# A change to a kernel

A Trainium2 kernel in raw Bass. Each change is traced through the code before it is run; then its result is given, and at the end why.

## The inputs

From the reference program:

~~~python
D_MODEL = 1024
BATCH = 1
SEQ = 512
DEPTH = 2
CHUNK = 64
MIX_WIDTH = D_MODEL
ATT_HEADS = 8
ATT_HEAD_DIM = 64
ATT_WIDTH = ATT_HEADS * ATT_HEAD_DIM
LEFT_CHUNKS = 8
BAND = (LEFT_CHUNKS + 1) * CHUNK
REL_CLIP = 256
RET_HEADS = 4
RET_HEAD_DIM = 128
RET_WIDTH = RET_HEADS * RET_HEAD_DIM
SPLIT_WIDTHS = (ATT_WIDTH, ATT_WIDTH, ATT_WIDTH, ATT_WIDTH,
                RET_WIDTH, RET_WIDTH, RET_WIDTH, RET_WIDTH)
IN_WIDTH = sum(SPLIT_WIDTHS)
EPS = 1e-6
ROPE_BASE = 10000.0
NEG_INF = -1e30
DEPTH_2 = 1
D_MIX = D_MODEL
N_MIXERS = 4
GROUP_W = D_MIX // N_MIXERS
HEAD_DIM = 64
N_HEADS_GROUP = GROUP_W // HEAD_DIM
QK_SCALE = HEAD_DIM ** -0.5
POOL_WINDOWS = (2, 4, 8, 16)
POOL_CH = GROUP_W // len(POOL_WINDOWS)
MAX_WINDOW = 16
RWKV_DECAY_LORA = 64
RWKV_A_LORA = 64
RWKV_GATE_LORA = 128
RWKV_COLS = 3 * GROUP_W + RWKV_DECAY_LORA + RWKV_A_LORA + RWKV_GATE_LORA
RWKV_GN_EPS = 64e-5
GLA_GATE_LORA = 16
GLA_GATE_TAU = 16.0
GLA_COLS = 4 * GROUP_W + GLA_GATE_LORA
def setup_inputs(seed=0):
    out = dict(first_inputs(seed))
    for name, value in second_inputs(seed + 1).items():
        if name != "x":
            out[name + "_2"] = value
    return out
def setup_inputs(seed=0):
    import zlib
    import numpy as np
    out = dict(_drawn_inputs(seed))
    spreads = {}
    factors = {'rel_bias': 6.771,
     'pool_b_2': 8.0,
     'rwkv_w2_2': 2.879,
     'rwkv_k_k_2': 15.825,
     'rwkv_ln_w_2': 2.683,
     'rwkv_ln_b_2': 29.314}
    for name, (base, spread) in spreads.items():
        noise = np.random.default_rng([zlib.crc32(name.encode()), seed]).standard_normal(out[name].shape)
        drawn = base * np.exp(spread * noise) if base else spread * noise
        out[name] = __import__('jax').numpy.asarray(drawn.astype(out[name].dtype))
    for name, factor in factors.items():
        out[name] = (out[name] * factor).astype(out[name].dtype)
    return out
~~~

## The kernel

This version passes the check below. Parts that the changes do not touch are left out, as marked.

~~~python
import itertools
import math
from contextlib import ExitStack
import concourse.bass as bass
import numpy as np
from concourse import mybir
F32 = mybir.dt.float32
F32R = mybir.dt.float32r
I32 = mybir.dt.int32
ALU = mybir.AluOpType
ACT = mybir.ActivationFunctionType
AX_X = mybir.AxisListType.X
P = 128
# ... lines 14 to 16 left out
TT = SEQ // P
CHUNK = 64
# ... lines 19 to 26 left out
G = 256
# ... lines 28 to 32 left out
ORDER = (32, 16, 8, 4, 2, 1, 64, 128, 256)
HALF_E = math.exp(-0.5)
# ... lines 35 to 38 left out
FFN_NORM, MIX_NORM, LAST_NORM = (2, 4), 3, 6
# ... lines 40 to 43 left out
TIME_BEFORE = {1: 0, 2: 1, MIX_NORM: 2, 4: MIX_NORM, LAST_NORM: 4}
ATT_STEPS = [(j, q) for j in range(ATT_HEADS // 2) for q in range(TT)]
# ... lines 46 to 59 left out
MIXER = {"same_head": (0, 128), "before": (128, 64), "upto": (192, 64), "pairs": (256, 7 * 128),
         "pairs_ts": (1152, 64), "restart": (1216, 512), "chunk_pairs": (1728, 6 * 64), "chunk_ident": (2112, 64)}
N_MIXER = 2176
SHARED_BY = {}
for _sem, _names in (
# ... lines 65 to 71 stand in the diff
        ("inverse by S", "Pm,Gv,W1")):
    SHARED_BY.update((_name, _sem) for _name in _names.split(","))
class Signals:
    def __init__(self, nc, ctx, known):
        self.nc, self.ctx, self.known = nc, ctx, known
        self.sems, self.count, self.at, self.bank = {}, {}, {}, {}
    def sem(self, name):
        if self.known is None:
            name = "counting"
        if name not in self.sems:
            self.sems[name] = self.ctx.enter_context(self.nc.semaphore(name.replace(" ", "_")))
# ... lines 83 to 86 left out
    def of(self, name, *key):
        if self.known is None:
            return self.sem(name), 1
        name, value = self.known[(name, *key)]
        return self.sem(name), value
class Engine:
    def __init__(self, e, signals):
        self.e, self.signals, self.last, self.seen = e, signals, None, {}
    def up(self, name, *key, by=1):
        s, sem = self.signals, SHARED_BY.get(name, name)
        s.count[sem] = s.count.get(sem, 0) + by
        s.at[(name, *key)] = self.last = (sem, s.count[sem])
        return s.sem(sem), by
    def mark(self, name, *key):
        if self.last:
            self.signals.at[(name, *key)] = self.last
    def before(self):
        return self.signals.sem(self.last[0]), self.last[1]
    def wait_ge(self, sem, value):
        if value > self.seen.get(sem.name, 0):
            self.seen[sem.name] = value
            self.e.wait_ge(sem, value)
# ... lines 109 to 133 left out
        self.nc, self.names, self.at, self.end = nc, names, -(-at // 32) * 32, end
    def room(self, name, *shape, dt=F32):
        self.names[name] = self.names.get(name, 0) + 1
        size = -(-int(np.prod(shape)) * 4 // 32) * 32
# ... lines 138 to 142 left out
class Memory:
# ... lines 144 to 155 left out
        self.ones = stay.room("ones", P)
# ... lines 157 to 160 left out
        self.small = stay.room("small", 256)
# ... lines 162 to 166 left out
        self.squares = {}
# ... lines 168 to 171 left out
        self.banks = [ctx.enter_context(nc.psum_tensor(f"bank{i}", [P, 512], F32)) for i in range(BANKS)]
# ... lines 173 to 175 left out
        for norm, at in ((FFN_NORM[0], self.gates_at), (FFN_NORM[1], self.scores_at)):
# ... lines 177 to 198 left out
        m.inverse = r.room("inverse", SEQ)
# ... lines 200 to 214 left out
    def mixers(self, region, rotary_at, xg_at, phase_at, end):
# ... lines 216 to 219 left out
        m.lora = r.room("lora", 2, G)
        m.gla_w2 = r.room("gla_w2", G)
        m.pool_w = r.room("pool_w", 2, 64)
# ... lines 223 to 228 stand in the diff
            kq, c2 = r.room(f"kq_{name}", 2, 2, SEQ), r.room(f"c_{name}", 2, SEQ)
            k2, q2 = kq[:, 0], kq[:, 1]
            m.operands[name] = (q2, k2, c2, r.room(f"v_{name}", TT, 512))
            if name == "hgrn":
# ... lines 233 to 236 left out
        m.near = r.room("near", 4, TT * P)
# ... lines 238 to 245 left out
        m.mixed = r.room("mixed", 8, SEQ)
        m.shifted = r.room("shifted", 2, SEQ)
        r = region(xg_at, phase_at)
        m.kkE, m.rE, m.bI, m.kI = (r.room(n, 2, SEQ) for n in ("kkE", "rE", "bI", "kI"))
# ... lines 250 to 252 left out
        m.sigma, m.cum, m.a_gate, m.tmp = (r.room(n, 2, SEQ) for n in ("sigma", "cum", "a_gate", "tmp"))
        m.eB = region(rotary_at, xg_at).room("eB", 2, SEQ)
# ... lines 255 to 258 left out
        m.M_rk, m.M_rb = (r.room(n, 4, TT * P)[:, :, 0:TT * CHUNK] for n in ("M_rk", "M_rb"))
        m.W2T = r.room("W2T", TT, 2, P)
        y_at = r.at
        m.Pm, m.A_ak = (r.room(n, k, TT * P)[:, :, 0:TT * CHUNK] for n, k in (("Pm", 4), ("A_ak", 2)))
        m.Gv = r.room("Gv", 4, TT * 64)
        r = region(factors_at, kept_at)
        m.X, m.XT, m.AT = (r.room(n, 4, TT * P)[:, :, 0:TT * CHUNK] for n in ("X", "XT", "AT"))
# ... lines 266 to 276 left out
        at, n = COLS[name]
        return self.cols[:, at:at + n]
    def col(self, name, i, rows=slice(0, P)):
        if name == GAINS[MID_NORM]:
            return self.mid_gain[:, i:i + 1]
        at = COLS[name][0] + i
        return self.cols[rows, at:at + 1]
    def table(self, name):
        at, n = MIXER[name]
        return self.mix.mixer[:, at:at + n]
# ... lines 287 to 297 left out
def flat(ap):
    return ap.rearrange("p a b -> p (a b)")
def tiles(ap):
    return ap.rearrange("p (a b) -> p a b", b=P)
def chunks(ap):
    return ap.rearrange("p (a b) -> p a b", b=CHUNK)
# ... lines 304 to 309 left out
def over_tiles(ap, n=TT):
    return ap.unsqueeze(1).to_broadcast([P, n, ap.shape[-1]])
def halves(ap, m, right, dims="p (n c) -> p n c"):
    v = ap.rearrange(dims, c=2 * m) if "t" not in dims else ap.rearrange(dims, t=TT, c=2 * m)
    at = slice(m, 2 * m) if right else slice(0, m)
# ... lines 315 to 324 left out
def blk(i):
    return slice(i * P, (i + 1) * P)
def heads(ap):
    return ap.rearrange("p (h d) -> p h d", d=64)
# ... lines 329 to 336 left out
def tensor_engine(e, s, mem, units):
    p, of, bank = Engine(e, s), s.of, s.bank
    banks, x = mem.banks, mem.x
    emptied, held, turn, used = [None] * BANKS, set(), [0], [0]
    def take(key, freed_by):
        i = turn[0] % BANKS
        while i in held:
            turn[0] += 1
            i = turn[0] % BANKS
        turn[0] += 1
        if emptied[i]:
            p.wait_ge(*of(*emptied[i]))
        bank[key], emptied[i] = i, freed_by
        return i
# ... lines 351 to 356 left out
    def group(out, pairs, *signal):
        for n, (lhsT, rhs) in enumerate(pairs):
            made = e.matmul(out, lhsT, rhs, start=n == 0, stop=n == len(pairs) - 1)
        if signal:
            made.then_inc(*p.up(*signal))
    def transposes(i, blocks, *signal):
        for n, in_ in enumerate(blocks):
            made = e.transpose(banks[i][:, blk(n)], in_, mem.ident)
        made.then_inc(*p.up(*signal))
# ... lines 366 to 378 left out
        for _ in range(n_units):
# ... lines 380 to 457 left out
        for k, (made, squares) in enumerate(sums):
# ... lines 459 to 489 left out
    def layer(n):
# ... lines 491 to 501 left out
        for _ in token_major("rv", n, 1, n):
# ... lines 503 to 528 left out
        for _ in beside:
# ... lines 530 to 595 left out
        for _ in filling:
            pass
        out = {}
        for step, (g, half, pair) in enumerate(OUT_STEPS):
# ... lines 600 to 606 left out
            for f in two:
                for key in range(4):
                    c = blk((f % 2) * 4 + key)
                    p.wait_ge(*(of("ret low", n, TT - 1) if half else of("att low", n, key)))
# ... lines 611 to 629 left out
        for what, f in order[first:AHEAD]:
# ... lines 631 to 634 left out
        for what, f in order[AHEAD + 1:]:
# ... lines 636 to 639 left out
    def keep_busy(n):
        i = take(("unread", turn[0]), None)
        for _ in range(n):
            e.matmul(banks[i][:, :], mem.ones, mem.inv_rms, start=True, stop=True)
    def warm():
        i = take(("unread", turn[0]), None)
        p.wait_ge(*of("unread ones"))
        for _ in range(6):
            e.matmul(banks[i][:, :], mem.ones, mem.cos, start=True, stop=True)
    def mixers():
# ... lines 650 to 662 left out
        def linear_attention(name, fill):
            q2, k2, c2, v2 = m.operands[name]
            fill(0)
            p.wait_ge(*of("decay summed", name, 1))
            for two in HEAD_PAIRS:
                out = [take(("near", name, h), ("near", name, h)) for h in two]
                for t in range(TT):
                    for h, i in zip(two, out):
                        r, g = head_tile(h)
                        made = e.matmul(banks[i][:, blk(t)], k2[r, g, blk(t)], q2[r, g, blk(t)], start=True, stop=True)
                        if t == TT - 1:
                            made.then_inc(*p.up("near product", name, h))
            def scores(n):
                size, x2 = ORDER[n], m.E2[n % 2]
                p.wait_ge(*of("factors", name, n))
# ... lines 678 to 700 left out
                                    made.then_inc(*p.up("pairs", name, n, h))
                p.mark("factors read", name, n)
            for n in range(len(ORDER)):
# ... lines 704 to 714 stand in the diff
                p.wait_ge(*of("near done", name))
                p.wait_ge(*of("far", name, last - 1 + half, 3))
                p.wait_ge(*of(landed("v", 3), name, 3))
                for t in (2 * half, 2 * half + 1):
                    for h in HEADS:
                        v_cols = slice(h * 64, (h + 1) * 64)
                        products = [(m.near[:, near_slot(h), blk(t)], v2[:, t, v_cols])]
# ... lines 722 to 733 left out
        def gla_steps():
            projected("gla a", 0, "gla a landed")
            yield
            for f in range(2):
                i = take(("gla gate", f), ("gla sized", f))
                p.wait_ge(*of("gla a landed"))
# ... lines 740 to 753 left out
        linear_attention("hgrn", fill_hgrn)
        def rwkv_steps():
            for f in range(8):
# ... lines 757 to 763 stand in the diff
                    p.wait_ge(*of("rwkv tanh"))
                    group(banks[i][:, :], [(m.lora[r, 0, blk(f)], m.mixed[r, 6, :])], what + " in", f)
            i = take(("key norm",), ("key floored",))
            p.wait_ge(*of("key squares"))
# ... lines 768 to 774 stand in the diff
                p.wait_ge(*of("rwkv sigmoid"))
# ... lines 776 to 787 stand in the diff
            if n < 2:
                next(values_g)
                next(projections)
            elif n < 6:
# ... lines 792 to 798 left out
        linear_attention("gla", fill_gla)
        for _ in operand_prep:
            pass
        p.mark("TensorE at", "inverse")
        inverse(m)
# ... lines 804 to 813 stand in the diff
                        r, f = head_tile(h)
                        at = slice(P * t + CHUNK * c, P * t + CHUNK * c + CHUNK)
                        made = e.matmul(banks[i][rows_of(c), in_chunk(t)], left[r, f, at], right[r, f, at],
                                        start=True, stop=True)
                        if t == TT - 1 and c:
                            made.then_inc(*p.up(what + " product", h))
# ... lines 820 to 823 left out
                    made = e.matmul(out(banks[i], t, c), left(t, c), right(t, c), start=True, stop=True)
            made.then_inc(*p.up(*key))
        def chunk_of(ap):
# ... lines 827 to 836 stand in the diff
                      "bonus in")
        bonus = take(("bonus",), ("bonus",))
        held.add(bonus)
        for two in HEAD_PAIRS:
            gram("AT", two, m.bI, m.kkE)
# ... lines 842 to 851 left out
        def side_products():
            for two in HEAD_PAIRS:
                gram("A_ak", two, m.kI, m.kkE)
                yield
                for h in two:
                    v_cols = slice(G + h * 64, G + (h + 1) * 64)
                    p.wait_ge(*of("A_ak", h))
# ... lines 859 to 867 left out
        for size in (2, 4, 8, 16, 32):
            half_of = lambda ap, right, size=size: lambda t, c: halves(ap[rows_of(c), in_chunk(t)], size, right)
            compact = lambda b, t, c, size=size: b[rows_of(c), t * 32:(t + 1) * 32].rearrange("p (n c) -> p n c", c=size)
            def product(h):
                p.wait_ge(*of("below", size, h))
                p.wait_ge(*of("X made", size, h))
                per_chunk(("Pm product", size, h), ("Pm", size, h), chunk_of(m.CT[:, h % 2, :]),
                          chunk_of(m.X[:, h, :]), whole)
            def updates(h):
                p.wait_ge(*of("Pm", size, h))
                p.wait_ge(*of("XT made", size, h))
# ... lines 879 to 893 left out
        for _ in side:
            pass
        for two in HEAD_PAIRS:
            for h in two:
                p.wait_ge(*of("Gv", h))
                p.wait_ge(*of("XT made", 64, h))
# ... lines 900 to 978 left out
        for _ in filler:
# ... lines 980 to 1008 left out
def vector_engine(e, s, mem, units):
    v, of, x = Engine(e, s), s.of, mem.x
    done, used = [0], [0]
    def bank(*key):
        return mem.banks[s.bank[key]]
    def tt(out, a, b, op, *signal):
        v.wait_ge(*v.before())
        e.tensor_tensor(out, a, b, op).then_inc(*v.up(*signal))
    def ts(out, a, s1, s2, op0, op1, *signal):
        v.wait_ge(*v.before())
        e.tensor_scalar(out, a, s1, s2, op0, op1).then_inc(*v.up(*signal))
    def stt(out, a, scalar, b, op0, op1, *signal):
        v.wait_ge(*v.before())
        e.scalar_tensor_tensor(out=out, in0=a, scalar=scalar, in1=b, op0=op0, op1=op1).then_inc(*v.up(*signal))
# ... lines 1023 to 1028 left out
    def scan(out, data, *signal):
        v.wait_ge(*v.before())
        e.tensor_tensor_scan(out, mem.table("restart"), data, 0.0, ALU.mult, ALU.add).then_inc(*v.up(*signal))
# ... lines 1032 to 1035 left out
    STEP = ("VectorE step",)
# ... lines 1037 to 1050 left out
        for _ in range(n):
# ... lines 1052 to 1089 left out
        n, (inv_mid, squares, inv_ffn) = MID_NORM, (mem.mid_roots[:, k, :] for k in range(3))
# ... lines 1091 to 1129 left out
    def layer(n):
        m, small = mem.layers[n], mem.small
# ... lines 1132 to 1171 left out
        for _ in product("rv", 1):
# ... lines 1173 to 1189 left out
        for _ in beside:
# ... lines 1191 to 1216 left out
        def scores(j, q):
            keys = (q + 1) * P
            if not (j or q):
                v.wait_ge(*of("ret values", n, RET_HEADS - 1))
            for k in range(2):
# ... lines 1222 to 1224 left out
                if 4 * j + q >= 2:
                    before = ATT_STEPS[4 * j + q - 2]
# ... lines 1227 to 1252 left out
        for _ in filling:
# ... lines 1254 to 1269 left out
        for step, (g, half, pair) in enumerate(OUT_STEPS):
# ... lines 1271 to 1313 left out
    def mixers():
        m, n, small = mem.mix, MIX_NORM, mem.small
# ... lines 1316 to 1324 left out
        def linear_attention(name, fill, mix):
# ... lines 1326 to 1331 left out
            def logs(n):
# ... lines 1333 to 1341 left out
                if n >= 2:
                    v.wait_ge(*of("factors read", name, n - 2))
                elif name == "gla":
                    v.wait_ge(*of("factors read", "hgrn", len(ORDER) - 1 - n))
# ... lines 1346 to 1350 left out
            def factors(n):
                exps, k_and_q = by_halves(flat(m.E2[n % 2]), flat(k2), flat(q2), ORDER[n])
# ... lines 1353 to 1357 left out
            for h in HEADS:
                v.wait_ge(*of("near product", name, h))
                tt(tiles(m.near[:, near_slot(h), :]), tiles(bank("near", name, h)[:, :]), over_tiles(mem.ident), ALU.mult,
                   "near", name, h)
            def scores(n):
# ... lines 1363 to 1365 left out
                for k in range(2):
                    data = bank("pairs", name, n, k)[:, :].rearrange("p (t n c) -> p t n c", t=2 * TT, c=size)
                    near = flat(m.near[:, 2 * k:2 * k + 2, :]).rearrange("p (t n c) -> p t n c", t=2 * TT, c=2 * size)
                    v.wait_ge(*of("pairs", name, n, k))
                    v.wait_ge(*v.before())
                    e.copy_predicated(near[:, :, :, size:], mem.pair_mask(size, 2 * TT).bitcast(I32),
                                      data).then_inc(*v.up("pairs taken", name, n, k))
            for n in range(len(ORDER)):
                mix(n)
                if n + 1 < len(ORDER):
# ... lines 1376 to 1385 stand in the diff
                squares = groups_of(flat(k2 if name == "hgrn" else mem.square), G)
                v.wait_ge(*of("mixed landed", name, 1))
                tt(squares, y, y, ALU.mult, *STEP)
                width = G if name == "hgrn" else 64
                n_norms = TT * G // width
# ... lines 1391 to 1401 stand in the diff
                use()
                yield
        lb, e_lb, keep_lb = small[:, 160:162], small[:, 162:164], small[:, 164:166]
        logits = mem.cols[:, COLS["lb_logits"][0]:COLS["lb_logits"][0] + 2]
        tt(e_lb, logits, logits, ALU.subtract, "lb centred")
# ... lines 1407 to 1411 left out
        q2, k2, c2, _ = m.operands["hgrn"]
        low = m.E2[0]
        for f in range(2):
            use()
            v.wait_ge(*of("hgrn q", f))
            tt(q2[:, f, :], bank("hgrn q", f)[:, :], mem.inv_rms, ALU.mult, "hgrn q landed", f)
            use()
            v.wait_ge(*of("hgrn k", f))
            tt(k2[:, f, :], bank("hgrn k", f)[:, :], mem.inv_rms, ALU.mult, "hgrn k landed", f)
            v.wait_ge(*of("hgrn silu", f))
            v.wait_ge(*of("hgrn sigmoid", f))
# ... lines 1423 to 1427 left out
        v.wait_ge(*of("hgrn logs"))
        tt(c2, c2, low, ALU.add, *STEP)
        def gla_steps():
            q2, k2, c2, v2 = m.operands["gla"]
            use()
            v.wait_ge(*of("gla a", 0))
            tt(m.ga[0:16, :], bank("gla a", 0)[0:16, :], mem.inv_rms[0:16, :], ALU.mult, "gla a landed")
            yield
            for f in range(2):
                v.wait_ge(*of("gla gate", f))
                ts(c2[:, f, :], bank("gla gate", f)[:, :], mem.col("gla_b", f), 0.0, ALU.add, ALU.min, "gla low", f)
            for f in range(2):
                use()
                v.wait_ge(*of("gla q", f))
# ... lines 1442 to 1444 left out
                v.wait_ge(*of("gla k", f))
                tt(k2[:, f, :], bank("gla k", f)[:, :], mem.inv_rms, ALU.mult, "gla k landed", f)
                if f:
                    v.wait_ge(*of("gla logs"))
                    tt(flat(c2), flat(c2), flat(v2[:, 0:2, :]), ALU.subtract, *STEP)
                yield
        values_h, others, values_g = value_steps("hgrn"), gla_steps(), value_steps("gla")
# ... lines 1452 to 1457 left out
        finish_hgrn = linear_attention("hgrn", fill_hgrn, lambda n: None)
        mu = mem.cols[:, COLS["rwkv_mu"][0]:COLS["rwkv_mu"][0] + 8]
        ts(small[:, 100:108], mu, -1.0, 1.0, ALU.mult, ALU.add, "kept")
        def rwkv_steps():
            for f in range(8):
                shifted = m.shifted[:, f % 2, :]
                use()
                v.wait_ge(*of("rwkv", f))
                if f >= 2:
                    v.wait_ge(*of("rwkv own", f - 2))
                tt(shifted, bank("rwkv", f)[:, :], mem.inv_rms, ALU.mult, "rwkv landed", f)
                yield
                v.wait_ge(*of("rwkv own", f))
# ... lines 1471 to 1506 stand in the diff
            if n < 6:
# ... lines 1508 to 1514 stand in the diff
                    next(projections)
            else:
# ... lines 1517 to 1520 left out
        finish_gla = linear_attention("gla", fill_gla, mix_gla)
        for _ in operand_prep:
# ... lines 1523 to 1525 left out
    def inverse(m, finish_gla):
        fence("inverse")
        def masked(what, out, h, mask):
            v.wait_ge(*of(what + " product", h))
            tt(chunks(out), chunks(bank(what, h)[:, 0:TT * CHUNK]), over_tiles(mask), ALU.mult, what, h)
        def first_pairs(what, ap, h, mask, *signal):
            v.wait_ge(*of(what + " product", h))
# ... lines 1533 to 1545 stand in the diff
                    if h >= 2:
                        v.wait_ge(*of("Gv product", h - 2))
                    masked("A_ak", m.A_ak[:, h % 2, :], h, mem.table("before"))
# ... lines 1549 to 1558 left out
        for size in (2, 4, 8, 16, 32):
            def update(what, ap, right, h):
                part = halves(ap, size, right)
                v.wait_ge(*of(what + " step", size, h))
                tt(part, part, bank(what + " step", size, h)[:, 0:128].rearrange("p (n c) -> p n c", c=size),
                   ALU.add, what + " made", 2 * size, h)
            for h in HEADS:
                if h >= 2:
                    next(side, None)
# ... lines 1568 to 1573 stand in the diff
        for f in range(2):
            for c in (0, 1):
                v.wait_ge(*of("W2T product", f, c))
                ts(m.W2T[:, :, f, rows_of(c)], chunks(bank("W2T product", f, c)[:, 0:TT * CHUNK]), 1.0, None,
                   ALU.mult, ALU.bypass, "W2T", 2 * f + c)
    def recurrence(m):
        fence("recurrence")
        small, out_r = mem.small, m.y_tok["rwkv"]
# ... lines 1582 to 1602 left out
        def finish_tile(t):
            out, squares = out_r[:, t, :], m.U[:, t, :]
            mean, var = small[:, 128 + 8 * t:132 + 8 * t], small[:, 132 + 8 * t:136 + 8 * t]
            per_head = lambda ap: ap.unsqueeze(2).to_broadcast([P, 4, 64])
            v.wait_ge(*of("rwkv out landed", t))
# ... lines 1608 to 1613 left out
            v.wait_ge(*of("rwkv root", t))
# ... lines 1615 to 1621 left out
            rounded_low(m.y_low[part], tiles(bank("turned y", "rwkv", t)[:, 0:G]), m.y_high[part], "rwkv", t)
            yield
        filler, finishing = output_parts(), [finish_tile(i) for i in range(TT)]
        n_chunks = SEQ // CHUNK
        for c in range(n_chunks):
# ... lines 1627 to 1631 left out
            if c < n_chunks - 1:
# ... lines 1633 to 1635 left out
                v.wait_ge(*of("S read", c))
# ... lines 1637 to 1648 left out
        for _ in filler:
# ... lines 1650 to 1674 left out
def scalar_engine(e, s, mem, units, t):
    a, of, x = Engine(e, s), s.of, mem.x
    done, used = [0], [0]
    def bank(*key):
        return mem.banks[s.bank[key]]
    def act(out, in_, *signal, func=ACT.Identity, scale=1.0, bias=0.0, accum=None):
        if a.last:
            a.wait_ge(*a.before())
        e.activation(out, in_, func, bias=bias, scale=scale, accum_out=accum).then_inc(*a.up(*signal))
    STEP = ("ScalarE step",)
# ... lines 1685 to 1699 left out
        for _ in range(n):
# ... lines 1701 to 1714 left out
    def square(norm, f):
        before = TIME_BEFORE.get(norm)
# ... lines 1717 to 1742 left out
        n, (inv_mid, squares, inv_ffn) = MID_NORM, (mem.mid_roots[:, k, :] for k in range(3))
# ... lines 1744 to 1771 left out
    def layer(n):
        m, small = mem.layers[n], mem.small
# ... lines 1774 to 1781 left out
        def product(name, pieces):
            for u in range(KT // 2):
                use()
                for piece in range(pieces):
                    if u == KT // 2 - 1 and piece == pieces - 1:
                        for i in range(TT):
                            if landed(name, i) == name + " landed by S":
                                a.wait_ge(*of(name, n))
                                a.wait_ge(*of("rms side", n))
                                act(m.tok[name][:, i, :], bank(name, n, i)[:, :], landed(name, i), n, i,
                                    scale=mem.inv_rms_t[:, i:i + 1],
                                    func=ACT.Silu if name == "rg" else ACT.Identity)
                    yield
        for _ in product("rv", 1):
# ... lines 1796 to 1812 left out
        for _ in beside:
# ... lines 1814 to 1835 left out
        def turn_probs(j, q):
            keys = (q + 1) * P
# ... lines 1838 to 1872 left out
        for _ in filling:
            pass
        use()
        for j in range(4):
            a.wait_ge(*of("ag scaled", n, j))
# ... lines 1878 to 1883 left out
        for step, (g, half, pair) in enumerate(OUT_STEPS):
# ... lines 1885 to 1892 left out
    def feed_forward(w):
# ... lines 1894 to 1902 left out
        for f in range(FT):
            b = f % 2
            use(units_at(f))
            a.wait_ge(*of("gate scaled", w, f))
# ... lines 1907 to 1910 left out
    def mixers():
        m, n, small = mem.mix, MIX_NORM, mem.small
# ... lines 1913 to 1915 left out
        def linear_attention(name, fill):
            q2, k2, c2, v2 = m.operands[name]
            def factor(n):
# ... lines 1919 to 1921 left out
                scale = 1.0 if name == "hgrn" else 1.0 / 16
# ... lines 1923 to 1942 left out
            for n in range(len(ORDER)):
                if n + 1 < len(ORDER):
                    factor(n + 1)
                    fill(n + 1)
                elif name == "gla":
                    fill(n + 1)
                scores(n)
            if name == "hgrn":
# ... lines 1951 to 1958 stand in the diff
                a.wait_ge(*of("mean square", name))
                act(ms, ms, "root", name, func=ACT.Sqrt, scale=1.0 / width, bias=EPS)
            return finish
        def bend_gate(name):
            gate = m.operands[name][3][:, :, G:]
            a.wait_ge(*of(landed("v", TT - 1), name, TT - 1))
            act(gate, gate, "gate bent", name, func=ACT.Sigmoid if name == "hgrn" else ACT.Silu)
        def value_steps(name):
            for u in range(KT // 2):
                use()
                if u == KT // 2 - 1:
                    a.wait_ge(*of("v", name))
                    for i in range(TT):
                        act(m.operands[name][3][:, i, :], bank("v", name, i)[:, :], "v landed by S", name, i,
                            scale=mem.inv_rms_t[:, i:i + 1])
# ... lines 1974 to 1977 left out
        q2, k2, c2, _ = m.operands["hgrn"]
        low = m.E2[0]
        for f in range(2):
            use()
            a.wait_ge(*of("hgrn q landed", f))
            act(q2[:, f, :], q2[:, f, :], "hgrn silu", f, func=ACT.Silu)
            use()
            a.wait_ge(*of("hgrn k landed", f))
# ... lines 1986 to 1990 left out
        def gla_steps():
# ... lines 1992 to 1994 left out
            for f in range(2):
                a.wait_ge(*of("gla low", f))
# ... lines 1997 to 2009 left out
        values_h, others, values_g = value_steps("hgrn"), gla_steps(), value_steps("gla")
        def fill_hgrn(n):
            if n == 0:
# ... lines 2013 to 2015 left out
                for f in range(2):
                    for r in (slice(0, 64), slice(64, 128)):
                        a.wait_ge(*of("pool out", f, r.start))
                        act(m.y_pool[r, f, :], bank("pool out", f, r.start)[r, :], "y pool", f, r.start,
                            scale=mem.col("pool_scale", f, r), bias=small[r, 168 + f:169 + f])
            else:
                next(values_h if n < 3 else others if n < 8 else values_g)
        finish_hgrn = linear_attention("hgrn", fill_hgrn)
        def rwkv_steps():
            for f in range(8):
                use()
                a.wait_ge(*of("rwkv landed", f))
# ... lines 2028 to 2059 stand in the diff
            if n < 2:
                next(values_g)
                if n == 0:
# ... lines 2063 to 2084 stand in the diff
        fence("inverse")
        for i in range(TT):
            for name, out in (("tokA", m.tokA), ("tokB", m.tokB)):
                a.wait_ge(*of(name + " turned", i))
# ... lines 2089 to 2095 stand in the diff
                for h in two:
                    a.wait_ge(*of("Gv product", h))
                    a.wait_ge(*of("y made", "gla"))
# ... lines 2099 to 2103 left out
        for size in (2, 4, 8, 16, 32):
            def product(h):
                a.wait_ge(*of("Pm product", size, h))
                act(m.Pm[:, h, :], bank("Pm product", size, h)[:, 0:TT * CHUNK], "Pm", size, h)
            product(0)
            product(1)
            for h in HEADS:
                if h + 2 < 4:
# ... lines 2112 to 2117 stand in the diff
        for h in HEADS:
            a.wait_ge(*of("W1 product", h))
            act(m.W1[:, :, h * 64:(h + 1) * 64], groups_of(bank("W1 product", h)[:, 0:TT * 64], 64), "W1", h)
    def recurrence(m):
        fence("recurrence")
        small = mem.small
        for f in range(2):
            act(m.y_high[:, f, :], m.y_pool[:, f, :], "y high", "pool", f)
        for k, (name, f) in enumerate((name, f) for name in ("hgrn", "gla") for f in range(2)):
            a.wait_ge(*of("turned y", name, f))
            act(m.y_high[:, 2 + k, :], bank("turned y", name, f)[:, :], "y high", name, f,
                scale=mem.col(name + "_norm", f))
# ... lines 2130 to 2135 left out
        def tile_root(i):
            var = small[:, 132 + 8 * i:136 + 8 * i]
            a.wait_ge(*of("rwkv var", i))
            act(var, var, "rwkv root", i, func=ACT.Sqrt, scale=1.0 / 64, bias=GN_EPS)
        def tile_high(i):
            part = (slice(None), slice(6, 8), blk(i))
            a.wait_ge(*of("turned y", "rwkv", i))
            act(m.y_high[part], tiles(bank("turned y", "rwkv", i)[:, 0:G]), "y high", "rwkv", i)
        filler = output_parts()
        n_chunks = SEQ // CHUNK
        for c in range(n_chunks):
            if c < n_chunks - 1:
                if c >= 2:
                    a.wait_ge(*of("S", c - 1))
                for f in range(2):
                    act(m.fades[c % 2][:, f, :], mem.table("same_head"), "faded", c,
                        scale=m.eB[:, f, 64 * c + 63:64 * c + 64])
            next(filler)
            i = c // 2
            if c % 2 == 1:
                a.wait_ge(*of("rwkv out", i))
# ... lines 2157 to 2165 left out
        for _ in filler:
# ... lines 2167 to 2173 left out
    a.wait_ge(*of("ones"))
# ... lines 2175 to 2192 left out
def gpsimd_engine(e, s, mem, t):
    g, of = Engine(e, s), s.of
    STEP = ("GpSimdE step",)
    def tt(out, a, b, op, *signal):
        if g.last:
            g.wait_ge(*g.before())
        e.tensor_tensor(out, a, b, op).then_inc(*g.up(*signal))
# ... lines 2200 to 2204 left out
    def pool_squares(norm):
        for f in range(1, KT - (norm == LAST_NORM)):
            g.wait_ge(*of("square", norm, f))
            if norm == MID_NORM and f == 1:
                g.wait_ge(*of("squares weighed", 0))
            tt(mem.square_sum, mem.square_sum, mem.square_of(norm, f), ALU.add, "squares pooled", norm, f)
    def layer(n):
# ... lines 2212 to 2222 left out
        g.wait_ge(*of("rotated", n, "rk", 1))
# ... lines 2224 to 2263 left out
    def inverse(m):
# ... lines 2265 to 2271 left out
        def gate_steps():
            bonus = mem.small[:, 112:128]
# ... lines 2274 to 2287 left out
        for size in (2, 4, 8, 16, 32):
# ... lines 2289 to 2307 left out
    q, of, x = Engine(e, s), s.of, mem.x
# ... lines 2309 to 2330 left out
        mem, units = Memory(nc, ctx), unit_order(t)
# ... lines 2332 to 2352 left out
        at, n = MIXER[name]
        mixer[:, at:at + n] = a.reshape(a.shape[0], n)
    put("same_head", (r // 64 == c // 64).astype(f32))
    row, col = r % CHUNK, np.arange(CHUNK)[None, :]
# ... lines 2357 to 2428 left out
    _, known = program(None)
    nc, _ = program(known)
    got = run_bass_kernel_spmd(nc, [arrays], core_ids=[0]).results[0]["outT"]
    return got.transpose(2, 1, 0).reshape(1, SEQ, D)
~~~

## The check

Each version is built for the chip and then run in the instruction-level simulator with its race detector on. The run must end, and the outputs must be finite and agree with the reference within bounds. A version can fail by a data race, a semaphore race, a deadlock, NaN or inf, wrong values, a read of memory that it has not written, or a refusal by the build. The simulator fills memory that was never written with NaN and refuses most reads of bytes that still belong to an earlier tile.

## Change 1, to the kernel above

~~~diff
--- before.py
+++ after.py
@@ -65,7 +65,7 @@
         ("rwkv operands by T", "sigma in,a gate in,gate out,key norm,key turned,bonus in,tokA turned,tokB turned"),
         ("rwkv operands by S", "rwkv tanh,rwkv sigmoid,sigma,a gate,g tok,key squares,key spread,rwkv exps,rwkv fades,bonus,tokA,tokB,"
                                "rwkv own,X preset,XT preset"),
-        ("rwkv operands by V", "key floored,key scaled,sigma summed,sigma before,rE,rwkv landed,rwkv mixed"),
+        ("rwkv operands by V", "key floored,key scaled,sigma summed,bonus products,kkE,kI,rE,rwkv landed,rwkv mixed"),
         ("inverse by T", "AT product,X product,A_ak product,Gv product,M_rk product,M_rb product,W1 product,"
                          "W2T product,X step,XT step,Pm product"),
         ("inverse by V", "X made,AT,X,XT made,A_ak,M_rk,M_rb,W2T"),
@@ -223,6 +223,7 @@
         m.y_pool = r.room("y_pool", 2, SEQ)
         m.ga = r.room("ga", SEQ)
         m.y_tok = {name: r.room(f"y_{name}", TT, G) for name in ("hgrn", "rwkv", "gla")}
+        m.key_sq = flat(m.y_tok["rwkv"]).rearrange("p (f n) -> p f n", f=2)
         first_at = r.at
         m.operands = {}
         for name in ("hgrn", "gla"):
@@ -704,11 +705,11 @@
                 if n + 1 < len(ORDER):
                     fill(n + 1)
                 if name == "gla" and n == len(ORDER) - 1:
-                    keep_busy(3)
+                    fill(len(ORDER))
+                    keep_busy(2)
                 scores(n)
-            if name == "gla":
-                keep_busy(1)
-            fill(len(ORDER))
+            if name == "hgrn":
+                fill(len(ORDER))
             last = len(ORDER) - 1
             for half in range(2):
                 i = take(("mixed", name, half), ("mixed landed", name, half))
@@ -757,7 +758,6 @@
                 projected("rwkv", f, "rwkv landed", f)
                 yield
         def operand_steps():
-            yield
             for f in range(2):
                 for what, r in (("sigma", slice(0, 64)), ("a gate", slice(64, 128))):
                     i = take((what, f), (what, f))
@@ -768,7 +768,13 @@
             for t in range(TT):
                 for f in range(2):
                     at = 4 * t + 2 * f
-                    group(banks[i][:, at:at + 2], [(m.kI[:, f, blk(t)], mem.table("same_head")[:, 0:P:64])], "key norm")
+                    group(banks[i][:, at:at + 2], [(m.key_sq[:, f, blk(t)], mem.table("same_head")[:, 0:P:64])], "key norm")
+            yield
+            yield
+            for f in range(2):
+                i = take(("key turned", f), ("key scaled", f))
+                p.wait_ge(*of("key spread"))
+                transposes(i, [flat(m.key_sq)[:, blk(2 * t + f)] for t in range(TT)], "key turned", f)
             yield
             for half in range(2):
                 i = take(("gate out", half), ("g tok", half))
@@ -776,12 +782,6 @@
                 for j in range(2):
                     group(banks[i][:, j * G:(j + 1) * G], [(m.mixed[:, 7, blk(2 * half + j)], m.lora[:, 1, :])],
                           "gate out", half)
-            for f in range(2):
-                i = take(("key turned", f), ("key scaled", f))
-                p.wait_ge(*of("key spread"))
-                transposes(i, [flat(m.kI)[:, blk(2 * t + f)] for t in range(TT)], "key turned", f)
-            yield
-            yield
             yield
         projections, operand_prep = rwkv_steps(), operand_steps()
         def fill_gla(n):
@@ -804,10 +804,10 @@
         p.mark("TensorE at", "recurrence")
         recurrence(m)
     def inverse(m):
-        before_products = ("rE",)
+        operand_of = {"AT": "kkE", "X": "kkE", "A_ak": "kI", "M_rk": "rE", "M_rb": "rE"}
         def gram(what, two, left, right):
             out = [take((what, h), {"AT": ("XT made", 2, h), "X": ("X made", 2, h)}.get(what, (what, h))) for h in two]
-            p.wait_ge(*of(*before_products))
+            p.wait_ge(*of(operand_of[what]))
             for t in range(TT):
                 for c in (0, 1):
                     for h, i in zip(two, out):
@@ -827,10 +827,12 @@
             return lambda t, c: ap[rows_of(c), in_chunk(t)]
         whole = lambda b, t, c: b[rows_of(c), in_chunk(t)]
         def turn_operands(t):
+            p.wait_ge(*of("kI"))
             for name, pair in (("tokA", (m.kkE, m.kI)), ("tokB", (m.bI, m.mixed[:, 4:6, :]))):
                 i = take((name, t), (name, t))
                 transposes(i, [pair[n // 2][:, n % 2, blk(t)] for n in range(4)], name + " turned", t)
         def bonus_sums(t):
+            p.wait_ge(*of("bonus products"))
             for f in range(2):
                 at = 4 * t + 2 * f
                 group(banks[bonus][:, at:at + 2], [(m.sigma[:, f, blk(t)], mem.table("same_head")[:, 0:P:64])],
@@ -1376,10 +1378,11 @@
                     logs(n + 1)
                 if n:
                     scores(n - 1)
+                    if ORDER[n - 1] == 64:
+                        v.mark("near done", name)
                 if n + 1 < len(ORDER):
                     factors(n + 1)
                     fill(n + 1)
-            v.mark("near done", name)
             fill(len(ORDER))
             mix(len(ORDER))
             def finish():
@@ -1391,11 +1394,13 @@
                 ms = small[:, 128:128 + n_norms]
                 split = lambda ap: ap.rearrange("p t (h d) -> p (t h) d", d=width)
                 reduce(ms, split(squares), "mean square", name)
+                yield
                 v.wait_ge(*of("root", name))
                 recip(ms, ms, *STEP)
                 tt(split(y), split(y), ms.unsqueeze(2).to_broadcast([P, n_norms, width]), ALU.mult, *STEP)
                 v.wait_ge(*of("gate bent", name))
                 tt(y, y, v2[:, :, G:], ALU.mult, "y made", name)
+                yield
             return finish
         def value_steps(name):
             for u in range(KT // 2):
@@ -1471,36 +1476,35 @@
                 stt(m.mixed[:, f, 1:], shifted[:, 0:SEQ - 1], mem.col("rwkv_mu", f), m.mixed[:, f, 1:],
                     ALU.mult, ALU.add, "rwkv mixed", f)
                 yield
-        rr, rk, kk, eI = m.mixed[:, 0:2, :], m.mixed[:, 2:4, :], m.bI, m.rE
+        rr, rk, kk, eI = m.mixed[:, 0:2, :], m.mixed[:, 2:4, :], m.kI, m.rE
         def operand_steps():
-            yield
             norms = small[:, 176:192]
             v.wait_ge(*of("key norm"))
             ts(norms, bank("key norm")[:, 0:16], 1e-24, None, ALU.max, ALU.bypass, "key floored")
             yield
-            v.wait_ge(*of("sigma", 1))
-            for f in range(2):
-                scan(m.cum[:, f, :], m.sigma[:, f, :], "sigma summed", f)
-            tt(m.tmp, m.cum, m.sigma, ALU.subtract, "sigma before")
             for f in range(2):
                 v.wait_ge(*of("key turned", f))
                 stt(kk[:, f, :], rk[:, f, :], mem.col("rwkv_k_k", f), bank("key turned", f)[:, :], ALU.mult, ALU.mult,
                     "key scaled", f)
             yield
+            for f in range(2):
+                v.wait_ge(*of("sigma", f))
+                scan(m.cum[:, f, :], m.sigma[:, f, :], "sigma summed", f)
+            yield
             v.wait_ge(*of("a gate", 1))
-            v.wait_ge(*of("rwkv exps"))
-            tt(m.kkE, kk, m.tmp, ALU.mult, *STEP)
             tt(m.bI, kk, m.a_gate, ALU.mult, *STEP)
-            stt(m.bI, m.bI, -1.0, eI, ALU.mult, ALU.mult, *STEP)
-            yield
             for f in range(2):
                 ts(m.tmp[:, f, :], m.a_gate[:, f, :], 1.0, mem.col("rwkv_k_a", f), ALU.subtract, ALU.mult, *STEP)
                 stt(rk[:, f, :], m.tmp[:, f, :], 1.0, rk[:, f, :], ALU.add, ALU.mult, *STEP)
-                stt(m.sigma[:, f, :], rr[:, f, :], mem.col("rwkv_r_k", f), rk[:, f, :], ALU.mult, ALU.mult, *STEP)
-            yield
-            tt(m.kI, rk, eI, ALU.mult, *STEP)
+                stt(m.sigma[:, f, :], rr[:, f, :], mem.col("rwkv_r_k", f), rk[:, f, :], ALU.mult, ALU.mult,
+                    "bonus products")
             v.wait_ge(*of("rwkv fades"))
-            tt(m.rE, rr, m.eB, ALU.mult, "rE")
+            stt(m.bI, m.bI, -1.0, eI, ALU.mult, ALU.mult, *STEP)
+            by_chunk = lambda ap: flat(ap).rearrange("p (n c) -> p n c", c=CHUNK)
+            out, keys, fades = by_chunk(m.kkE), by_chunk(kk), by_chunk(m.eB)
+            ts(out[:, :, 0:1], keys[:, :, 0:1], 1.0, None, ALU.mult, ALU.bypass, *STEP)
+            tt(out[:, :, 1:], keys[:, :, 1:], fades[:, :, 0:CHUNK - 1], ALU.mult, "kkE")
+            tt(m.kI, rk, eI, ALU.mult, "kI")
             yield
         projections, operand_prep = rwkv_steps(), operand_steps()
         def fill_gla(n):
@@ -1508,7 +1512,8 @@
                 if n < 2:
                     next(values_g)
                 if n == 0:
-                    finish_hgrn()
+                    for _ in finish_hgrn():
+                        pass
                 next(projections)
                 if n in (2, 4):
                     next(projections)
@@ -1533,13 +1538,15 @@
             v.wait_ge(*v.before())
             e.copy_predicated(chunks(ap), over_tiles(mask).bitcast(I32),
                               chunks(bank(what, h)[:, 0:TT * CHUNK])).then_inc(*v.up(*signal))
-        v.wait_ge(*of("X preset"))
-        v.wait_ge(*of("XT preset"))
         for h in HEADS:
             masked("AT", m.AT[:, h, :], h, mem.table("before"))
+            v.wait_ge(*of("XT preset", h))
             first_pairs("AT", m.XT[:, h, :], h, mem.chunk_pairs(1), "XT made", 2, h)
+            v.wait_ge(*of("X preset", h))
             first_pairs("X", m.X[:, h, :], h, mem.table("pairs_ts"), "X made", 2, h)
-        finish_gla()
+        tt(m.rE, m.mixed[:, 0:2, :], m.eB, ALU.mult, "rE")
+        finishing = finish_gla()
+        next(finishing)
         def side_products():
             for two in HEAD_PAIRS:
                 for h in two:
@@ -1568,6 +1575,8 @@
                 if size < 32:
                     update("X", m.X[:, h, :], False, h)
                 update("XT", m.XT[:, h, :], True, h)
+            if size == 2:
+                next(finishing)
             next(side, None)
         for _ in side:
             pass
@@ -1951,8 +1960,13 @@
                 fill(len(ORDER))
             for half in range(2):
                 a.wait_ge(*of("mixed", name, half))
+                if name == "gla" and half:
+                    preset("XT", m.XT)
                 act(m.y_tok[name][:, 2 * half:2 * half + 2, :], groups_of(bank("mixed", name, half)[:, :], G),
                     "mixed landed", name, half, scale=0.125 if name == "hgrn" else 1.0)
+                if name == "gla" and not half:
+                    a.wait_ge(*of("factors read", "gla", len(ORDER) - 1))
+                    preset("X", m.X)
             def finish():
                 width = G if name == "hgrn" else 64
                 ms = small[:, 128:128 + TT * G // width]
@@ -2028,32 +2042,34 @@
                 a.wait_ge(*of("kept"))
                 act(m.mixed[:, f, :], m.shifted[:, f % 2, :], "rwkv own", f, scale=small[:, 100 + f:101 + f])
                 yield
+        def key_squares():
+            a.wait_ge(*of("rwkv mixed", 3))
+            for f in range(2):
+                act(m.key_sq[:, f, :], m.mixed[:, 2 + f, :], "key squares", func=ACT.Square, scale=mem.col("rwkv_k_k", f))
+        def low_rank_tanh():
+            a.wait_ge(*of("rwkv mixed", 6))
+            act(m.mixed[0:64, 6, :], m.mixed[0:64, 6, :], "rwkv tanh", func=ACT.Tanh)
         def operand_steps():
+            yield
+            a.wait_ge(*of("key inverse"))
+            act(heads(flat(m.key_sq)), small[:, 176:192].unsqueeze(2).to_broadcast([P, 16, 64]), "key spread")
             a.wait_ge(*of("rwkv mixed", 7))
-            act(m.mixed[0:64, 6, :], m.mixed[0:64, 6, :], "rwkv tanh", func=ACT.Tanh)
             a.wait_ge(*of("xg read", MIX_NORM))
-            for f in range(2):
-                act(m.kI[:, f, :], m.mixed[:, 2 + f, :], "key squares", func=ACT.Square, scale=mem.col("rwkv_k_k", f))
-            yield
             for f in range(2):
                 for what, out, bias in (("sigma", m.sigma, "rwkv_w0"), ("a gate", m.a_gate, "rwkv_a0")):
                     a.wait_ge(*of(what + " in", f))
                     act(out[:, f, :], bank(what, f)[:, :], what, f, func=ACT.Sigmoid, bias=mem.col(bias, f))
             act(m.mixed[:, 7, :], m.mixed[:, 7, :], "rwkv sigmoid", func=ACT.Sigmoid)
-            a.wait_ge(*of("key norm"))
-            a.wait_ge(*of("key inverse"))
-            act(heads(flat(m.kI)), small[:, 176:192].unsqueeze(2).to_broadcast([P, 16, 64]), "key spread")
-            yield
+            act(small[:, 250:251], mem.ones[:, 0:1], *STEP, func=ACT.Exp)
+            yield
+            yield
+            a.wait_ge(*of("sigma summed", 1))
+            act(m.rE, m.cum, "rwkv exps", func=ACT.Exp, scale=HALF_E)
+            act(m.eB, m.cum, "rwkv fades", func=ACT.Exp, scale=-HALF_E)
             for half in range(2):
                 a.wait_ge(*of("gate out", half))
                 act(m.g_tok[:, 2 * half:2 * half + 2, :], groups_of(bank("gate out", half)[:, :], G),
                     "g tok", half)
-            yield
-            a.wait_ge(*of("sigma before"))
-            act(m.tmp, m.tmp, *STEP, func=ACT.Exp, scale=-HALF_E)
-            act(m.rE, m.cum, "rwkv exps", func=ACT.Exp, scale=HALF_E)
-            act(m.eB, m.cum, "rwkv fades", func=ACT.Exp, scale=-HALF_E)
-            yield
             yield
         projections, operand_prep = rwkv_steps(), operand_steps()
         def fill_gla(n):
@@ -2063,22 +2079,23 @@
                     finish_hgrn()
                 next(projections)
             elif n < 6:
+                if n == 2:
+                    bend_gate("gla")
                 next(projections)
                 if n in (2, 4):
                     next(projections)
+                if n == 3:
+                    key_squares()
+                elif n == 4:
+                    low_rank_tanh()
             else:
                 next(operand_prep)
-            if n == 4:
-                bend_gate("gla")
-        def preset(name, out, behind):
-            a.wait_ge(*(of(behind, "gla", len(ORDER) - 1) if name == "X" else of(behind, "gla", 1)))
+        def preset(name, out):
             for h in HEADS:
-                act(chunks(out[:, h, :]), over_tiles(mem.table("chunk_ident")), name + " preset")
+                act(chunks(out[:, h, :]), over_tiles(mem.table("chunk_ident")), name + " preset", h)
         finish_gla = linear_attention("gla", fill_gla)
         for _ in operand_prep:
             pass
-        preset("X", m.X, "factors read")
-        preset("XT", m.XT, "mixed")
         inverse(m, finish_gla)
         recurrence(m)
     def inverse(m, finish_gla):
@@ -2089,7 +2106,6 @@
                 act(out[:, i, :], bank(name, i)[:, :], name, i)
         a.wait_ge(*of("bonus in"))
         act(mem.small[:, 112:128], bank("bonus")[:, 0:16], "bonus")
-        finish_gla()
         def side_products():
             for two in HEAD_PAIRS:
                 yield
@@ -2112,6 +2128,8 @@
                     product(h + 2)
                 else:
                     next(side, None)
+            if size == 2:
+                finish_gla()
             next(side, None)
         for _ in side:
             pass
~~~

### Trace

1. The hunks, in the diff's order.
- `SHARED_BY`: drops "sigma before"; adds "bonus products", "kkE", "kI" to the VectorE semaphore.
- `m.key_sq`: a [128, 2, 512] view of `y_tok["rwkv"]`, no new space.
- TensorE gla loop: `fill(9)` moves before `scores(8)`.
- TensorE `operand_steps`: regrouped; "key norm" and "key turned" read `key_sq`.
- TensorE `gram`, `turn_operands`, `bonus_sums`: separate waits replace the one on "rE".
- VectorE: "near done" marked earlier; `finish` becomes a two-step generator.
- VectorE operands: `kk` is now `m.kI`; `kkE` is built from shifted `eB`.
- VectorE `finish_hgrn` is drained by a loop.
- VectorE `inverse`: preset waits per head; `rE` written here; second `next(finishing)` after size 2.
- ScalarE: presets move into the "mixed" loop; `key_squares`, `low_rank_tanh` split off; steps reordered; a dummy Exp into `small[:, 250:251]`; `bend_gate` at n = 2.
- ScalarE `inverse`: `finish_gla()` moves to after the head loop of size 2.

2. `key_sq`: is it written before each read, and is the overwrite ordered? TT·G = 4·256 = 1024 = 2·512, so the view fits. ScalarE writes both halves after "rwkv mixed" 3. The key "key squares" keeps the second count, so TensorE's wait covers both. "key spread" overwrites it and has lost `of("key norm")`. It keeps `of("key inverse")`; VectorE's "key floored" waits on "key norm", whose key holds the last of the 8 groups. The producer of "key inverse" is left out. The transposes wait on "key spread".

3. `kk` in `m.kI`, in the region at `xg_at`. VectorE writes it after "key turned" f. The chain no longer passes ScalarE's "xg read" wait, since "key spread" now precedes it. TensorE issues the transposes at `fill(8)`, after the eight projections of fills 0 to 5. The Trainium skill, "TensorE: Matmul & The Clock Gate", states that matmuls start and end in program order, so the projections' reads have ended. Other readers of that region are left out. The final `tt(m.kI, rk, eI, ...)` follows the `kkE` reads of `kk` through `v.before()`.

4. `kkE` values. Old: exp(−h·(cum − sigma)). Inside a chunk cum[t] − sigma[t] = cum[t−1], so the factor is `eB[t−1]`, and 1 at the restart. New: column 0 is copied, columns 1 to 63 are `keys[1:] * fades[0:63]`, over 1024/64 = 16 chunks. This agrees when "restart" cuts every 64; `eB[:, f, 64 * c + 63]` in `recurrence` uses the same period. Both reads follow `of("rwkv fades")`, which also covers `eI`, written one act earlier. All operands are fp32 SBUF on VectorE, which is legal.

5. `rE` and `sigma`. `m.rE` holds `eI` until VectorE's `bI` and `kI` have read it; the later `tt(m.rE, ...)` is chained behind them by `v.before()`. "M_rk" and "M_rb" wait on "rE". "AT" and "X" wait on "kkE", issued after the last write of `bI`. `turn_operands` waits on "kI", the last operand write. `bonus_sums` waits on the second "bonus products". `sigma` is overwritten after both scans on the same engine chain. Each reader has its wait.

6. "near done": `ORDER[6] == 64`, so the mark falls at n = 7, after `scores(6)`. A near block is 128 wide and a level writes `c=2 * size`, so 64 is the largest level that fits; the branch for 128 and 256 is left out, and TensorE still waits on "far". Presets: X keeps "factors read" 8, and XT follows `of("mixed", "gla", 1)`, as before. `preset` is defined before the gla call, and the hgrn call short-circuits on the name.

7. Waits in the gla loop. ScalarE projections run f0, f1, (f2, f3), f4, (f5, f6), f7 at n = 0 to 5, so "rwkv own" 3 and 6 precede the new waits on "rwkv mixed" 3 and 6. Operand steps: TensorE gives "key norm" at fill 6, nothing at 7, "key turned" at 8, "gate out" at 9. ScalarE gives nothing at 6, "key spread" and the sigmoids at 7, nothing at 8, exps and "g tok" at 9. VectorE: floored, scaled, scans, products. TensorE's `fill(8)` needs ScalarE's fill 7, which needs VectorE's first step. ScalarE's fill 9 needs "sigma summed" 1, VectorE's third step, and VectorE's fourth needs "rwkv fades". These waits form a chain. Where VectorE calls these steps, and the bank counts of `scores`, are left out.

8. "y made" for gla, producer side. VectorE's first `next(finishing)` ends at `reduce(ms, ..., "mean square", name)`. The second, after the head loop of size 2, begins with `v.wait_ge(*of("root", name))` and only then reaches `tt(y, y, v2[:, :, G:], ALU.mult, "y made", name)`. "root" comes from ScalarE's `finish`: `act(ms, ms, "root", name, func=ACT.Sqrt, ...)`. So "y made" gla needs ScalarE to have run `finish_gla()`.

9. Consumer side: does ScalarE wait for "y made" before it issues "root"? Its generator reads `for two in HEAD_PAIRS:`, `yield`, `for h in two:`, `of("Gv product", h)`, `a.wait_ge(*of("y made", "gla"))`. The size 2 trip by hand:
- `product(0)`, `product(1)`.
- h = 0: `product(2)`. h = 1: `product(3)`.
- h = 2: first `next(side)`, which stops at the leading `yield`.
- h = 3: second `next(side)`, which enters the first pair and emits the wait on "y made" gla.
- Only after the loop: `if size == 2: finish_gla()`.
The wait is emitted, because `seen` holds only counts that ScalarE already waits for, and no printed ScalarE line waits for "y made" earlier. In the passing version `finish_gla()` stood before `side_products`, so "root" preceded this wait; the removal takes that order away. Lines 2099 to 2103, which create `side`, are left out; an earlier `next(side)` there would bring the wait sooner still.

10. The cycle. The Trainium skill, "PSUM — Partial Sum Buffer", states that the ScalarE and VectorE queues are strict FIFO. ScalarE stands at "y made" gla with the Sqrt behind it. VectorE stands at "root" gla at the latest, with "y made" behind it; it may stall sooner on an "XT step" that TensorE cannot issue for want of a bank freed by "Gv". No third engine raises either signal. The counting pass `program(None)` records both values, so the build has no missing key.

11. Remainder. The dummy Exp reads `mem.ones` after ScalarE's `of("ones")` wait; other users of `small[:, 250]` are left out. `ms` at columns 128 to 144 does not meet "bonus" at 112 to 128. `bend_gate("gla")` at n = 2 keeps its wait on the landed values.

12. Weighing. Steps 2 to 7 show no fault in the printed lines; a race through unseen users of the `xg_at` region or of `small[:, 250]` is only possible. The cycle of steps 8 to 10 holds on every schedule and is met in the size 2 trip of `inverse`, before any output is compared. The forecast is a deadlock between ScalarE waiting for "y made" gla and VectorE waiting for "root" gla.

Verdict before the run: it deadlocks (chance of passing: 4 in 100).

### Result

The version deadlocked.

~~~text
DeadlockException: Deadlock detected!
simulate(): machine quiescent with 5 timeline(s) still parked — deadlock:
  Core 0: DVE waits for ACT, ACT waits for DVE.
  Core 0: DVE is stuck at I-11419 (EventSemaphore, just before kernel.py:1027): root (Sem232) is 1 and must be >= 2. ACT I-14532 (Activation, kernel.py:1692) would add 1, but comes 4 instructions after I-14528, where ACT is stuck.
  Core 0: ACT is stuck at I-14528 (EventSemaphore, just before kernel.py:1692): y_made (Sem175) is 1 and must be >= 2. DVE I-11425 (TensorTensor, kernel.py:1018) would add 1, but comes 4 instructions after I-11419, where DVE is stuck.
  Core 0: PL is stuck at I-15427 (EventSemaphore, just before kernel.py:2217): y_made (Sem175) is 1 and must be >= 2. DVE I-11425 (TensorTensor, kernel.py:1018) would add 1, but comes 4 instructions after I-11419, where DVE is stuck.
  Core 0: PE is stuck at I-6394 (EventSemaphore, just before kernel.py:824): inverse_by_S (Sem234) is 4 and must be >= 7. ACT I-14529 (Activation, kernel.py:1692) would add 1, but comes 1 instruction after I-14528, where ACT is stuck; 23 more instructions would add to it.
  Core 0: SP is stuck at I-15890 (DMACopy, kernel.py:2330): weights_split (Sem129) is 177 and must be >= 178. DVE I-11585 (TensorTensor, kernel.py:1018) would add 1, but comes 109 instructions after I-11419, where DVE is stuck; 75 more instructions would add to it.
~~~

## Trying a fix

Steps 8 to 10 name this cycle: DVE at I-11419 waits for "root" (1, needs 2), ACT at I-14528 for "y_made" (1, needs 2). The Sqrt, I-14532, must precede the side step; PL, PE and SP are stuck behind those two.

~~~diff
--- before.py
+++ after.py
@@ -2128,7 +2128,7 @@
                     product(h + 2)
                 else:
+                    if (size, h) == (2, 2):
+                        finish_gla()
                     next(side, None)
-            if size == 2:
-                finish_gla()
             next(side, None)
         for _ in side:
~~~

ScalarE now issues the Sqrt after the four "Pm" of size 2 and before any side step of that loop. Its "mean square" is produced before VectorE's size loop, so "root" releases "y made", then "Gv". The order within "inverse by S" stays as it was. A later wait or wrong values, which the deadlock hid, remain possible: "A_ak" is now written before "y made", likely over gla bytes already read. Chance of passing: 80 in 100.

The patched version passed the check.

The pass confirms the cycle and shows no second fault; the patched version was not run on a chip. The patch cures the fault: the Sqrt needs only "mean square" from VectorE's first step. It keeps the call behind all four size 2 products and gives up only its place behind the head loop. Between "Pm" 3 and h = 3's side step would also do. What "A_ak" overlies was a guess at left-out lines.

## Why change 1 failed

The rule comes from the code: an engine may not wait for a signal whose producer needs an instruction later in the waiting engine's own stream. A chip would hang too: the Trainium skill, "PSUM — Partial Sum Buffer", states that the ScalarE and VectorE queues are strict FIFO.

The trace in hindsight. Step 9 decided it, by placing the wait on "y made" ahead of `finish_gla()`; steps 8 and 10 closed the cycle. Step 10's doubt is settled: DVE reached "root" itself, while PE stopped on inverse_by_S. On step 9's doubt about an earlier `next(side)`, the pass shows only that the wait on "y made" is not emitted before h = 2, since a single earlier call would stop at the leading `yield`. The message fits h = 3: the Sqrt stands four instructions behind the wait. Steps 2, 3, 6, 7 and 11 rested on left-out lines; the patched version keeps those lines and passed, so the checker found no race at `xg_at` or `small[:, 250:251]`. The trace named no second fault, and the run showed none.

To carry over. When a call that raises a semaphore is moved later in an engine's stream, list every wait that it now follows, including the waits that a generator emits at its `next()` calls. Check that none of those waits depends, directly or through other engines, on the moved instruction.
